# A change to a kernel

A Trainium2 kernel in Tile. Each change is traced through the code before it is run; then its result is given, and at the end why.

## The inputs

From the reference program:

~~~python
D_MODEL = 1024
BATCH = 1
SEQ = 512
DEPTH = 2
GRID_W = 64
PLE_DIM = 256
AB_WIDTH = D_MODEL // 2
NA_HEADS = 8
NA_HEAD_DIM = AB_WIDTH // NA_HEADS
NA_WIN_ROWS = 8
NA_WIN_COLS = 16
S5_GROUP = 16
S5_GROUPS = AB_WIDTH // S5_GROUP
S5_STATE = 64
RET_HEADS = 4
RET_QK_DIM = D_MODEL // RET_HEADS
RET_V_DIM = 2 * RET_QK_DIM
RET_CHUNK = 128
ROPE_BASE = 10000.0
D_FF = 2816
CONV_W = 3
N_EVEN = (DEPTH + 1) // 2
N_ODD = DEPTH // 2
EPS = 1e-6
kernel_name = 'hybrid_natten_s5_retnet_encoder'
F32 = jnp.float32
~~~

The reference program's inputs, by name, type and shape:

~~~text
x: float32 [1, 512, 1024]
p: float32 [2, 1, 512, 256]
ab_norm: float32 [1, 1024]
ab_w_in: float32 [1, 1024, 2048]
na_rpb: float32 [1, 8, 15, 31]
s5_lambda_re: float32 [1, 2, 32, 64]
s5_lambda_im: float32 [1, 2, 32, 64]
s5_log_dt: float32 [1, 2, 32]
s5_b_re: float32 [1, 2, 32, 64, 16]
s5_b_im: float32 [1, 2, 32, 64, 16]
s5_c_re: float32 [1, 2, 32, 16, 64]
s5_c_im: float32 [1, 2, 32, 16, 64]
s5_d: float32 [1, 512]
s5_w_glu: float32 [1, 512, 512]
s5_b_glu: float32 [1, 512]
ab_w_out: float32 [1, 1024, 1024]
ret_norm: float32 [1, 1024]
ret_w_in: float32 [1, 1024, 6144]
ret_decay: float32 [1, 2, 4]
ret_w_out: float32 [1, 2048, 1024]
ffn_norm: float32 [2, 1024]
ffn_w_up: float32 [2, 1024, 5632]
ffn_conv_w: float32 [2, 3, 5632]
ffn_conv_b: float32 [2, 5632]
ffn_w_down: float32 [2, 2816, 1024]
ple_norm: float32 [2, 1024]
ple_w_gate: float32 [2, 1024, 1024]
ple_w_proj: float32 [2, 256, 1024]
final_norm: float32 [1024]
~~~

## The kernel

This version passes the check below. Parts that the changes do not touch are left out, as marked.

~~~python
from contextlib import ExitStack
import concourse.bass as bass
import concourse.tile as tile
from concourse import mybir
from concourse._compat import with_exitstack
F32 = mybir.dt.float32
F32R = mybir.dt.float32r
ACTF = mybir.ActivationFunctionType
ALU = mybir.AluOpType
AX = mybir.AxisListType
D = 1024
S = 512
KD = D // 128
FF = 2816
KF = FF // 128
EPS = 1e-6
PI = 3.1415925
TWO_PI = 6.283185307179586
C1 = 6.28125
C2 = 0.0019350051879882812
C3 = TWO_PI - C1 - C2
MAGIC = 12582912.0
V_NORM = {"ab": 0, "ret": 8, "ffn0": 16, "ffn1": 24, "ple0": 32, "ple1": 40, "fin": 48}
V_BGLU = 56
V_DEC = 60
V_CW = 68
V_CB = V_CW + 264
V_LRE = V_CB + 88
V_LIM = V_LRE + 32
V_LDT = V_LIM + 32
NV = V_LDT + 32
NT = 53
RAW_BUFS = 3
SPLIT_BUFS = 4
DMA_AHEAD = 6
SPLIT_AHEAD = 3
GLU_AT = 10
FILL = (0,) + (1,) * 11
W2_K = (0, 0, 0, 1, 1, 2, 2, 2)
W2_A = (1, 1, 1, 1, 1, 1, 1, 1, 0, 0, 0, 0, 0)
CARRY_A = (0, 0, 0, 0, 0, 0, 0, 0, 1, 1, 1, 1, 1)
LOCAL_V = (1, 2, 2, 2)
CARRY_F = (1, 1, 0, 0, 0)
HELD = 5
LAG = 3
HOLD = 2
W1_AT = 4
SQ_LAG = 1
DO_X = (0, 0, 0, 6, 6, 6, 6, 6)
DO_W = 6
PLE_POOL = 3
NOLAG = 7
@with_exitstack
def trunk_kernel(ctx, tc, xn, xp, pT, wts, vec, s5bc, ddiag, bias, cs, dst, ident, out):
    nc = tc.nc
    pe, act, dve, pool = nc.tensor, nc.scalar, nc.vector, nc.gpsimd
    n_chunks = wts.shape[0]
    const = ctx.enter_context(tc.tile_pool(name="const", bufs=1))
    wraw = ctx.enter_context(tc.tile_pool(name="wraw", bufs=RAW_BUFS))
    wspl = ctx.enter_context(tc.tile_pool(name="wspl", bufs=SPLIT_BUFS))
    tp = ctx.enter_context(tc.tile_pool(name="act", bufs=NT))
    pp = ctx.enter_context(tc.tile_pool(name="ps", bufs=8, space=bass.MemoryType.PSUM))
    dp = ctx.enter_context(tc.tile_pool(name="scr", bufs=1, space=bass.MemoryType.DRAM))
    seq = [0]
    extra = [None]
    def T(dt=F32, shape=(128, 512), special=False):
        seq[0] += 1
        if special and extra[0] is not None:
            return extra[0].tile(list(shape), dt, name=f"e{seq[0]}", tag="e")
        return tp.tile(list(shape), dt, name=f"t{seq[0]}", tag="t")
    def PS():
        seq[0] += 1
        return pp.tile([128, 512], F32, name=f"ps{seq[0]}", tag="ps")
    def f(ap):
        return ap.bitcast(F32) if ap.dtype == F32R else ap
    raws, parts, late = {}, {}, []
    st = {"dma": 0, "split": 0, "pos": 0, "cur": -1}
    def w_dma(upto):
        while st["dma"] <= min(upto, n_chunks - 1):
            c = st["dma"]
            raws[c] = wraw.tile([128, 1024], F32, name=f"wr{c}", tag="wr")
            if c > 0:
                nc.sync.dma_start(out=raws[c], in_=wts[c])
            st["dma"] += 1
    def w_split(upto):
        if upto >= n_chunks:
            while late:
                late.pop(0)()
        while st["split"] <= min(upto, n_chunks - 1):
            w_split1(st["split"])
    def w_split1(c):
        w_dma(c)
        raw = raws.pop(c)
        h = wspl.tile([128, 1024], F32R, name=f"wh{c}", tag="wh")
        l = wspl.tile([128, 1024], F32R, name=f"wl{c}", tag="wl")
        act.activation(out=h, in_=raw, func=ACTF.Copy)
        if c < 4:
            dve.tensor_tensor(out=l, in0=raw, in1=f(h), op=ALU.subtract)
        else:
            late.append(lambda: dve.tensor_tensor(out=l, in0=raw, in1=f(h), op=ALU.subtract))
            if len(late) > 1:
                late.pop(0)()
        parts[c] = (h, l)
        st["split"] += 1
        w_dma(c + RAW_BUFS)
    def weights(n=1):
        c, o = divmod(st["pos"], 8)
        if c != st["cur"]:
            st["cur"] = c
            parts.pop(c - 1, None)
            w_split(c + SPLIT_AHEAD)
        st["pos"] += n
        h, l = parts[c]
        return h[:, 128 * o:128 * (o + n)], l[:, 128 * o:128 * (o + n)]
    def mm3(ps, lhs, rhs, start, stop):
        pe.matmul(out=ps, lhsT=lhs[1], rhs=rhs[0], start=start, stop=False)
        pe.matmul(out=ps, lhsT=lhs[0], rhs=rhs[0], start=False, stop=False)
        pe.matmul(out=ps, lhsT=lhs[0], rhs=rhs[1], start=False, stop=stop)
    def proj(xs):
        ps = PS()
        for k, x in enumerate(xs):
            mm3(ps, weights(), x, k == 0, k == len(xs) - 1)
        return ps
    def proj2(xs):
        pss = [PS(), PS()]
        ws = [[weights() for _ in range(KD)]]
        c = st["cur"]
        w_split(c + 1)
        h, l = parts[c + 1]
        ws.append([(h[:, 128 * k:128 * k + 128], l[:, 128 * k:128 * k + 128]) for k in range(KD)])
        order = [(i, k) for i in range(2) for k in range(KD - HOLD)]
        order += [(i, k) for k in range(KD - HOLD, KD) for i in range(2)]
        for i, k in order:
            mm3(pss[i], ws[i][k], xs[k], k == 0, k == KD - 1)
        weights(8)
        return pss
    def tt(eng, out, a, b, op):
        eng.tensor_tensor(out=out, in0=a, in1=b, op=op)
    def split(src, scale=None, low=None, special=False):
        h, l = T(F32R, special=special), T(F32R, special=special)
        low = low or dve
        if scale is None:
            act.activation(out=h, in_=src, func=ACTF.Copy)
            low.tensor_tensor(out=l, in0=src, in1=f(h), op=ALU.subtract)
        else:
            act.activation(out=h, in_=src, func=ACTF.Copy, scale=scale)
            dve.scalar_tensor_tensor(out=l, in0=src, scalar=scale, in1=f(h), op0=ALU.mult, op1=ALU.subtract)
        return h, l
    ones = const.tile([128, 128], F32, name="ones")
    mhalf = const.tile([128, 4], F32, name="mhalf")
    vecs = const.tile([128, NV], F32, name="vecs")
    idn = const.tile([128, 128], F32, name="idn")
    nvec = const.tile([128, KD], F32, name="nvec")
    def vcol(i):
        return vecs[:, i:i + 1]
    class SumSq:
        def __init__(self, eng=None):
            self.slow = self.quick = self.last = None
            self.eng = eng or pool
        def add(self, x, fast=False, last=False, sq=False):
            t = T()
            if fast or last:
# ... lines 163 to 165 left out
                elif self.quick is None:
                    self.quick = t
                else:
                    tt(dve, self.quick, self.quick, t, ALU.add)
            else:
                if sq:
                    act.activation(out=t, in_=x, func=ACTF.Square)
                else:
                    tt(pool, t, x, x, ALU.mult)
                if self.slow is None:
                    self.slow = t
                else:
                    tt(self.eng, self.slow, self.slow, t, ALU.add)
        def parts(self):
            p = [t for t in (self.slow, self.quick) if t is not None]
            if len(p) == 2:
                tt(dve, p[0], p[0], p[1], ALU.add)
            return p[:1] + ([self.last] if self.last is not None else [])
    nrm = ctx.enter_context(tc.tile_pool(name="nrm", bufs=2))
    def rsqrt(r, v, half):
        tt(pool, r, v, half, ALU.pow)
        tt(dve, v, v, r, ALU.mult)
        tt(dve, v, v, r, ALU.mult)
        dve.tensor_scalar(v, v, -0.5, 1.5, ALU.mult, ALU.add)
        tt(dve, r, r, v, ALU.mult)
    class Rstd:
        def __init__(self, ss, n):
            ps = PS()
            parts = ss.parts()
            for j in range(4):
                for i, t in enumerate(parts):
                    pe.matmul(out=ps[:, j:j + 1], lhsT=t[:, 128 * j:128 * j + 128], rhs=ones[:, 0:1],
                              start=i == 0, stop=i == len(parts) - 1)
            r = nrm.tile([128, 4], F32, name=f"r{seq[0]}", tag="r")
            v = nrm.tile([128, 4], F32, name=f"v{seq[0]}", tag="v")
            dve.tensor_scalar(v, ps[:, 0:4], 1.0 / n, EPS, ALU.mult, ALU.add)
            rsqrt(r, v, mhalf)
            self.col = r
        def spread(self):
            pr = PS()
            for j in range(4):
                pe.transpose(out=pr[:, 128 * j:128 * j + 128], in_=self.col[:, j:j + 1].to_broadcast([128, 128]),
                             identity=idn)
            self.row = T()
            act.activation(out=self.row, in_=pr, func=ACTF.Copy)
    def norm_in(x, key, k):
        return split(x, scale=vcol(V_NORM[key] + k))
    class Next:
        def __init__(self, key, fast=(KD - 2, KD - 1)):
            self.key, self.ss, self.xg, self.x, self.late = key, SumSq(), [], [], []
            self.fast = fast
        def push(self, x):
            k = len(self.x)
            self.x.append(x)
            if self.key == "fin":
                act.activation(out=self.full[:, k], in_=x, func=ACTF.Copy, scale=vcol(V_NORM["fin"] + k))
            else:
                h, l = T(F32R), T(F32R)
                g = vcol(V_NORM[self.key] + k)
                act.activation(out=h, in_=x, func=ACTF.Copy, scale=g)
                self.xg.append((h, l))
                self.late.append(lambda: dve.scalar_tensor_tensor(
                    out=l, in0=x, scalar=g, in1=f(h), op0=ALU.mult, op1=ALU.subtract))
                while len(self.late) > (1 if k < NOLAG else 0):
                    self.late.pop(0)()
            self.ss.add(x, fast=k in self.fast, last=k == KD - 1 and self.key == "fin")
    pj_scr = dp.tile([2, KD, 128, 512], F32, name="pj_scr")
    def mixer0():
        ph = ExitStack()
        sp = ph.enter_context(tc.tile_pool(name="m0", bufs=1))
        XV = sp.tile([128, 2, 64, 32], F32, name="XV")
        Tm = sp.tile([128, 32, 128], F32, name="Tm")
        U = sp.tile([128, 32, 64], F32, name="U")
        u_scr = dp.tile([4, 128, 8, 8, 8], F32, name="u_scr")
        k_scr = dp.tile([16, 32, 15, 16], F32, name="k_scr")
# ... lines 241 to 243 left out
        nc.sync.dma_start(out=nvec, in_=vec[:, 0:KD])
        nc.sync.dma_start(out=raws[0][:, 0:512], in_=wts[0][:, 0:512])
        nc.sync.dma_start(out=xt[1], in_=xp[1])
        nc.sync.dma_start(out=raws[0][:, 512:1024], in_=wts[0][:, 512:1024])
        svec = sp.tile([128, 96], F32, name="svec")
        nc.sync.dma_start(out=svec, in_=vec[:, V_LRE:V_LRE + 96])
# ... lines 250 to 263 left out
        dve.memset(ones, 1.0)
        act.activation(out=mhalf, in_=ones[:, 0:4], func=ACTF.Copy, scale=-0.5)
        bre, bim, cre, cim = braw
        sm = {}
        def small(name, n=32):
            sm[name] = sp.tile([128, n], F32, name="sm_" + name)
            return sm[name]
        def ts(o, a, s1, s2=None, op0=ALU.mult, op1=None):
            if s2 is None:
                dve.tensor_scalar(o, a, s1, None, op0)
            else:
                dve.tensor_scalar(o, a, s1, s2, op0, op1)
        pwr = sp.tile([128, 9, 32], F32, name="pwr")
        pwi = sp.tile([128, 9, 32], F32, name="pwi")
        p1r = sp.tile([128, 32, 8], F32, name="p1r")
        p1i = sp.tile([128, 32, 8], F32, name="p1i")
        p2r = sp.tile([128, 8, 32], F32, name="p2r")
        p2i = sp.tile([128, 8, 32], F32, name="p2i")
        MA = sp.tile([128, 2, 32], F32, name="MA")
        MB = sp.tile([128, 2, 32], F32, name="MB")
        ta, tb = small("ta", 128), small("tb", 128)
        todo = []
        def q(fn, *a, **kw):
            todo.append(lambda: fn(*a, **kw))
        def do(n):
            while todo and n > 0:
                todo.pop(0)()
                n -= 1
        def prep_small():
# ... lines 293 to 329 left out
            for have in (1, 2, 4):
# ... lines 331 to 341 left out
                q(tt, dve, pwi[:, 1 + have:1 + have + n, :], x, y, ALU.add)
            lo, hi = slice(0, 64), slice(64, 128)
            for src, a, b in ((pwr, p1r, p2r), (pwi, p1i, p2i)):
                av = a.rearrange("p g j -> p j g")
# ... lines 346 to 352 left out
        def v16(t):
            return t.rearrange("p (g h) -> p g h", h=16)
        def prep_b():
            fr = sm["fr"].rearrange("p (g o) -> p g o", o=1).to_broadcast([128, 32, 16])
            fi = sm["fi"].rearrange("p (g o) -> p g o", o=1).to_broadcast([128, 32, 16])
            for name, x, y, op in (("r", bre, bim, ALU.subtract), ("i", bim, bre, ALU.add)):
                bb[name] = T()
                t1 = T()
                tt(dve, v16(bb[name]), v16(x), fr, ALU.mult)
                tt(dve, v16(t1), v16(y), fi, ALU.mult)
                tt(dve, bb[name], bb[name], t1, op)
# ... lines 364 to 379 left out
        w1pre = {}
        def outer(eng, q, pr, pi, br, bi, op, order="j h"):
            gs = slice(4 * q, 4 * q + 4)
            hj = order == "h j"
            sh = [128, 4, 16, 8] if hj else [128, 4, 8, 16]
            def pw(t):
                if hj:
                    return t[:, gs, :].rearrange("p g (o j) -> p g o j", o=1).to_broadcast(sh)
                return t[:, :, gs].rearrange("p j (g o) -> p g j o", o=1).to_broadcast(sh)
            def bc(t):
                if hj:
                    return v16(t)[:, gs, :].rearrange("p g (h o) -> p g h o", o=1).to_broadcast(sh)
                return v16(t)[:, gs, :].rearrange("p g (o h) -> p g o h", o=1).to_broadcast(sh)
            a, b = T(), T()
            av, bv = (t.rearrange("p (g x y) -> p g x y", g=4, x=sh[2]) for t in (a, b))
            tt(eng, av, pw(pr), bc(br), ALU.mult)
            tt(eng, bv, pw(pi), bc(bi), ALU.mult)
            tt(eng, a, a, b, op)
            return a
        def prep_w1(q, c):
            eng = dve
            if c == "r":
                w1pre[c, q] = outer(eng, q, p1r, p1i, bb["r"], bb["i"], ALU.subtract, "h j")
            else:
                w1pre[c, q] = outer(eng, q, p1r, p1i, bb["i"], bb["r"], ALU.add, "h j")
        def trans_w1(q, c):
            src = w1pre.pop((c, q))
            ps = PS()
            for g in range(4):
                pe.transpose(out=ps[:, 128 * g:128 * g + 128], in_=src[:, 128 * g:128 * g + 128], identity=idn)
            w1t[c, q] = T()
            act.activation(out=w1t[c, q], in_=ps, func=ACTF.Copy)
        w2 = {}
        def prep_w2(q, c):
            eng = dve
            if c == "r":
                w2[c, q] = outer(eng, q, p2r, p2i, cre, cim, ALU.add)
            else:
                w2[c, q] = outer(eng, q, p2r, p2i, cim, cre, ALU.subtract)
        def strips(q):
            ps = PS()
            for n, c in enumerate(("r", "i")):
                for i in range(4):
                    g = 4 * q + i
                    pe.matmul(out=ps[32 * i:32 * i + 32, 0:128],
                              lhsT=bb[c, g // 16][:, g % 16].rearrange("p d h -> p (d h)"),
                              rhs=w2[c, q][:, 128 * i:128 * i + 128], start=n == 0, stop=n == 1)
            act.activation(out=Tm[:, q, :], in_=ps[:, 0:128], func=ACTF.Copy)
        def strips0():
            ps = PS()
            for b in range(4):
                bs = slice(128 * b, 128 * b + 128)
                pe.matmul(out=ps[:, bs], lhsT=bb["r"][:, bs], rhs=cre[:, bs], start=True, stop=False)
                pe.matmul(out=ps[:, bs], lhsT=bb["i"][:, bs], rhs=cim[:, bs], start=False, stop=True)
            t = T()
            tt(dve, t, ps, ddg, ALU.add)
            tv = t.rearrange("p (b g n) -> p b g n", b=4, n=16)
            kv = k_scr.rearrange("h (b g) l n -> h b g l n", g=8)
            for g in range(8):
                nc.sync.dma_start(out=kv[:, :, g, 7, :], in_=tv[16 * g:16 * g + 16, :, g, :])
        def toeplitz():
            kv = k_scr.rearrange("h (q i) l n -> i h q (l n)", i=4)
            for i in range(4):
                nc.sync.dma_start(out=kv[i, :, :, 128:240], in_=Tm[32 * i:32 * i + 16, 0:8, 0:112])
                nc.sync.dma_start(out=kv[i, :, :, 0:112], in_=Tm[32 * i + 16:32 * i + 32, 0:8, 16:128])
            ks = k_scr.rearrange("h g l n -> h g (l n)")
            for j in range(8):
                nc.sync.dma_start(out=Tm[j::8], in_=ks[:, :, 16 * (7 - j):16 * (7 - j) + 128])
        ss = SumSq(dve)
        xg = []
        raw = raws.pop(0)
        h = wspl.tile([128, 1024], F32R, name="wh0", tag="wh")
        l = wspl.tile([128, 1024], F32R, name="wl0", tag="wl")
# ... lines 453 to 457 left out
        for k in range(KD):
            xg.append(split(xt[k], scale=nvec[:, k:k + 1]))
            do(DO_X[k])
            if k < 2:
                p = slice(512 * k, 512 * k + 512)
                act.activation(out=h[:, p], in_=raw[:, p], func=ACTF.Copy)
                dve.tensor_tensor(out=l[:, p], in0=raw[:, p], in1=f(h[:, p]), op=ALU.subtract)
            if k == W1_AT:
                w_split(1)
            if k >= SQ_LAG:
                ss.add(xt[k - SQ_LAG], sq=True)
        for k in range(KD - SQ_LAG, KD):
            ss.add(xt[k], sq=True)
        up = []
        def u_out(m):
            t = T()
            tt(dve, t.rearrange("p (j r c) -> p j r c", j=8, r=8),
               up[m].rearrange("p (c j r) -> p j r c", c=8, j=8),
               rr.rearrange("p (c j r) -> p j r c", c=8, j=8), ALU.mult)
            nc.sync.dma_start(out=u_scr[m].rearrange("p j r c -> p (j r c)"), in_=t)
            nc.sync.dma_start(out=U[:, 8 * m:8 * m + 8, :], in_=u_scr[m].rearrange("(g h) j r c -> (h j) g (r c)", h=16))
# ... lines 479 to 495 left out
        def states(c, b):
            ps = PS()
            pw = ps.rearrange("p (c g) -> p g c", g=8)
            for i in range(8):
                g = 8 * b + i
                pe.matmul(out=pw[:, i, :],
                          lhsT=w1t["ri"[c], g // 4][:, 128 * (g % 4):128 * (g % 4) + 128],
                          rhs=U[:, g, :], start=True, stop=True)
            pv = ps.rearrange("p (c g) -> p c g", g=8)
            act.activation(out=XV[0:64, c, :, 8 * b:8 * b + 8], in_=pv[0:64], func=ACTF.Copy)
            act.activation(out=XV[64:128, c, ::-1, 8 * b:8 * b + 8], in_=pv[64:128], func=ACTF.Copy)
        def after_trans(q):
            trans_w1(q, "r")
            trans_w1(q, "i")
            if q % 2 == 1:
                states(0, q // 2)
                states(1, q // 2)
        w2_at, st_at = [0], [0]
        def next_w2(n):
            for _ in range(n):
                if w2_at[0] < 16:
                    prep_w2(w2_at[0] // 2, "ri"[w2_at[0] % 2])
                    w2_at[0] += 1
        def next_strips():
            if st_at[0] < 8 and ("i", st_at[0]) in w2:
                strips(st_at[0])
                st_at[0] += 1
                if st_at[0] == 8:
                    toeplitz()
        X5 = XV.rearrange("p c (s j) g -> p c s j g", j=8)
        work = {"local": [], "carry": []}
        chunk = {}
        def run(what, n):
            for _ in range(min(n, len(work[what]))):
                work[what].pop(0)()
        def prep_chunk():
            A, B = (t.rearrange("p (c j g) -> p c j g", c=2, j=8) for t in (T(), T()))
            dve.tensor_copy(A[:, 0, 0, :], pwr[:, 8, :])
            dve.tensor_copy(B[:, 1, 0, :], pwi[:, 8, :])
            for n in (1, 2, 4):
                ar, ai = A[:, 0, 0:n, :], B[:, 1, 0:n, :]
                mr = A[:, 0, n - 1:n, :].to_broadcast([128, n, 32])
                mi = B[:, 1, n - 1:n, :].to_broadcast([128, n, 32])
                x = ta[:, 0:32 * n].rearrange("p (a b) -> p a b", b=32)
                y = tb[:, 0:32 * n].rearrange("p (a b) -> p a b", b=32)
                tt(dve, x, ar, mr, ALU.mult)
                tt(dve, y, ai, mi, ALU.mult)
                tt(dve, A[:, 0, n:2 * n, :], x, y, ALU.subtract)
                tt(dve, x, ar, mi, ALU.mult)
                tt(dve, y, ai, mr, ALU.mult)
                tt(dve, B[:, 1, n:2 * n, :], x, y, ALU.add)
            act.activation(out=A[:, 1], in_=A[:, 0], func=ACTF.Copy)
            act.activation(out=B[:, 0], in_=B[:, 1], func=ACTF.Copy, scale=-1.0)
            chunk["A"], chunk["B"] = A, B
        def local(j):
            sh = [128, 2, 8, 32]
            a, b = (t.rearrange("p (c s g) -> p c s g", c=2, s=8) for t in (T(), T()))
            def m(t):
                return t.rearrange("p c (o g) -> p c o g", o=1).to_broadcast(sh)
            tt(dve, a, X5[:, :, :, j - 1, :], m(MA), ALU.mult)
            tt(dve, b, X5[:, ::-1, :, j - 1, :], m(MB), ALU.mult)
            tt(dve, a, a, X5[:, :, :, j, :], ALU.add)
            tt(dve, X5[:, :, :, j, :], a, b, ALU.add)
        def carry(s):
            sh = [128, 2, 8, 32]
            a, b = (t.rearrange("p (c j g) -> p c j g", c=2, j=8) for t in (T(), T()))
            tt(dve, a, X5[:, :, s - 1, 7:8, :].to_broadcast(sh), chunk["A"], ALU.mult)
            tt(dve, b, X5[:, ::-1, s - 1, 7:8, :].to_broadcast(sh), chunk["B"], ALU.mult)
            tt(dve, a, a, X5[:, :, s], ALU.add)
            tt(dve, X5[:, :, s], a, b, ALU.add)
        for k in range(1, 8):
            work["local"].append(lambda k=k: local(k))
            work["carry"].append(lambda k=k: carry(k))
        qt, kt = [], []
        for n in range(8):
            if n < 7:
                prep_w1(n + 1, "r")
                prep_w1(n + 1, "i")
            if n == 2:
                prep_blk()
            ps = proj(xg) if n else q0
            t = T()
            if n < 4:
                dve.scalar_tensor_tensor(out=t, in0=ps, scalar=0.125, in1=rr, op0=ALU.mult, op1=ALU.mult)
                qt.append(t)
            else:
                tt(dve, t, ps, rr, ALU.mult)
                kt.append(t)
            if n:
                after_trans(n - 1)
# ... lines 586 to 589 left out
        def fk_load(i):
            fk[i] = [T(), T()]
            for k in range(2):
                nc.sync.dma_start(out=fk[i][k], in_=pT[i, k])
        bts = {}
        def bias_load(h):
            if h < 8:
                bts[h] = T()
                nc.sync.dma_start(out=bts[h], in_=bias[h])
        pv = [PS() for _ in range(4)]
        for kp in range(4):
            for i in range(2):
                k = 2 * kp + i
                w = weights(4)
                for j in range(4):
                    js = slice(128 * j, 128 * j + 128)
                    mm3(pv[j], (xg[k][0][:, js], xg[k][1][:, js]), w, k == 0, k == KD - 1)
            if kp < 2:
                bias_load(kp)
            if kp == 1:
                fk_load(0)
            if kp == 3:
                fk[0] = [split(t) for t in fk[0]]
            run("local", LOCAL_V[kp])
        vt = []
        for j in range(4):
            t = T()
            act.activation(out=t, in_=pv[j], func=ACTF.Copy, scale=rc[:, j:j + 1])
            vt.append(t)
        del xg
        qe = []
        for i in range(4):
            t = sp.tile([128, 128], F32, name=f"qe{i}")
            act.activation(out=t[:, 0:64], in_=qt[i][:, 0:64], func=ACTF.Copy)
            act.activation(out=t[:, 64:128], in_=qt[i][:, 448:512], func=ACTF.Copy)
            qe.append(t)
        mx = sp.tile([128, 8, 4], F32, name="mx")
        sums = sp.tile([128, 8, 4], F32, name="sums")
        P2 = {}
        PTs = {}
        def scores(h):
            rows = slice(64 * (h % 2), 64 * (h % 2) + 64)
            q, k = qt[h // 2], kt[h // 2]
            bt = bts.pop(h)
            bias_load(h + 2)
            for half in range(2):
                ps = PS()
                for i in range(2):
                    b = 2 * half + i
                    if b < 3:
                        lhs, rhs = q[rows, 64 + 128 * b:192 + 128 * b], k[rows, 128 * b:128 * b + 256]
                    else:
                        lhs, rhs = qe[h // 2][rows], k[rows].rearrange("p (a t) -> p a t", t=128)[:, ::3, :]
                    pe.matmul(out=ps[:, 256 * i:256 * i + 256], lhsT=lhs, rhs=rhs, start=True, stop=True)
                P = T()
                for i in range(2):
                    b = 2 * half + i
                    v = 256 * (b == 3)
                    dve.tensor_tensor_reduce(out=P[:, 256 * i:256 * i + 256], in0=ps[:, 256 * i:256 * i + 256],
                                             in1=bt[:, v:v + 256], scale=-1.0, scalar=3e38, op0=ALU.add,
                                             op1=ALU.min, accum_out=mx[:, h, b:b + 1])
                    act.activation(out=P[:, 256 * i:256 * i + 256], in_=P[:, 256 * i:256 * i + 256], func=ACTF.Exp,
                                   scale=-1.0, bias=mx[:, h, b:b + 1], accum_out=sums[:, h, b:b + 1])
                P2[h, half] = P
        def scale(h):
            for half in range(2):
                P = P2[h, half]
                dve.reciprocal(out=sums[:, h, 2 * half:2 * half + 2], in_=sums[:, h, 2 * half:2 * half + 2])
                sc = sums[:, h, 2 * half:2 * half + 2].rearrange("p (a o) -> p a o", o=1).to_broadcast([128, 2, 256])
                Pv = P.rearrange("p (a k) -> p a k", a=2)
                tt(dve, Pv, Pv, sc, ALU.mult)
        def transp(h):
            for half in range(2):
                P = P2.pop((h, half))
                ps = PS()
                for i in range(4):
                    pe.transpose(out=ps[:, 128 * i:128 * i + 128], in_=P[:, 128 * i:128 * i + 128], identity=idn)
                t = T()
                act.activation(out=t, in_=ps, func=ACTF.Copy)
                PTs[h, half] = t
        def values(m):
            ps = PS()
            for half in range(2):
                for i in range(2):
                    b = 2 * half + i
                    for n in range(2):
                        for e in range(2):
                            h = 2 * m + e
                            ov = ps[64 * e:64 * e + 64, :].rearrange("p (r c) -> p c r", c=64)
                            if b < 3:
                                o, j = ov[:, 8 + 16 * b:24 + 16 * b, :], b + n
                            else:
                                o, j = ov.rearrange("p (a e) r -> p a e r", e=8)[:, ::7], 3 * n
                            pe.matmul(out=o, lhsT=vt[j][:, 64 * h:64 * h + 64],
                                      rhs=PTs[h, half][:, 256 * i + 128 * n:256 * i + 128 * n + 128],
                                      start=n == 0, stop=n == 1)
            for e in range(2):
                for half in range(2):
                    PTs.pop((2 * m + e, half))
            h_, l_ = T(F32R), T(F32R)
            act.activation(out=h_, in_=ps, func=ACTF.Copy)
            tt(dve, l_, ps, f(h_), ALU.subtract)
            mix.append((h_, l_))
        kept = []
        def keep():
            i, n, t = kept.pop(0)
            nc.sync.dma_start(out=pj_scr[i, n], in_=t)
        fills = [(i, n) for i in range(2) for n in range(KD)]
        def fill(count):
            for _ in range(min(count, len(fills))):
                i, n = fills.pop(0)
                if i == 0 and n == 4:
                    fk[1] = [split(t) for t in fk[1]]
                ps = proj(fk[i])
                t = T()
                act.activation(out=t, in_=ps, func=ACTF.Copy)
                kept.append((i, n, t))
                if len(kept) > 1:
                    keep()
        mix = []
        xr = []
        def x_load(n):
            for k in range(len(xr), len(xr) + n):
                x = T()
                nc.sync.dma_start(out=x, in_=xn[k])
                xr.append(x)
        for step in range(10 + LAG):
            if step < 8:
                scores(step)
            if LAG <= step < 8 + LAG:
                transp(step - LAG)
            next_w2(W2_A[step])
            if step == 2:
                fk_load(1)
            if step == 6:
                prep_chunk()
            if step < 8:
                scale(step)
            run("carry", CARRY_A[step])
            if step >= LAG + 2 and (step - LAG) % 2 == 0:
                values((step - LAG) // 2 - 1)
            next_strips()
            if step < len(FILL):
                fill(FILL[step])
            if step >= 9:
                x_load(2)
        fill(16)
        keep()
        fk.clear()
        while st_at[0] < 8:
            next_w2(2)
            next_strips()
        def first_half(n, between=None):
            ps = PS()
            for k in range(4):
                mm3(ps, weights(), mix[k], k == 0, k == 3)
                if between:
                    between(k)
            tt(dve, xr[n], ps, xr[n], ALU.add)
        sph = {}
        def phases(b):
            gs = slice(8 * b, 8 * b + 8)
            for c in range(2):
                t = T()
                v = t.rearrange("p (g c) -> p g c", c=64)
                eng = dve
                eng.memset(v[0:64, :, 0:1], 0.0)
                eng.memset(v[64:128, :, 63:64], 0.0)
                act.activation(out=v[0:64, :, 1:64], in_=XV[0:64, c, 0:63, gs].rearrange("p c g -> p g c"),
                               func=ACTF.Copy)
                act.activation(out=v[64:128, :, 0:63], in_=XV[64:128, c, 62::-1, gs].rearrange("p c g -> p g c"),
                               func=ACTF.Copy)
                sph[b, c] = v
        flat = XV.rearrange("p a b c -> p (a b c)")
        G = flat[:, 0:2048].rearrange("p (m j i n) -> p m j i n", m=2, j=8, n=16)
        YG = flat[:, 2048:4096].rearrange("p (f i c) -> p f i c", f=4, i=8)
        yps = {}
        def y_mm(m, i):
            if i % 4 == 0:
                yps["ps"] = PS()
            ps = yps["ps"]
            for n in range(3):
                for e in range(2):
                    b = 2 * m + e
                    g = 8 * b + i
                    ws = slice(128 * (g % 4), 128 * (g % 4) + 128)
                    pe.matmul(out=ps[64 * e:64 * e + 64, 128 * (i % 4):128 * (i % 4) + 128],
                              lhsT=U[:, g, :] if n == 0 else sph[b, n - 1][:, i, :],
                              rhs=Tm[:, g, :] if n == 0 else w2["ri"[n - 1], g // 4][:, ws],
                              start=n == 0, stop=n == 2)
            if i % 4 == 3:
                act.activation(out=G[:, m, :, i - 3:i + 1, :].rearrange("p j i n -> p i j n"),
                               in_=ps.rearrange("p (i j n) -> p i j n", i=4, n=16), func=ACTF.Gelu)
        def y_out(m):
            for jh in range(2):
                ps = PS()
                for j in range(4):
                    pe.transpose(out=ps[:, 128 * j:128 * j + 128],
                                 in_=G[:, m, 4 * jh + j].rearrange("p i n -> p (i n)"), identity=idn)
                for e in range(2):
                    src = ps.rearrange("p (j e c) -> p j e c", j=4, e=2)[:, :, e, :]
                    if e == 0:
                        act.activation(out=YG[:, 2 * m + e, 4 * jh:4 * jh + 4, :], in_=src, func=ACTF.Copy)
                    else:
                        dve.tensor_copy(YG[:, 2 * m + e, 4 * jh:4 * jh + 4, :], src)
        for n in range(HELD):
            run("carry", CARRY_F[n])
            first_half(n)
        for b in range(4):
            phases(b)
        first_half(HELD)
        for m in range(2):
            for i in range(8):
                y_mm(m, i)
        y_out(0)
        first_half(HELD + 1)
        y_out(1)
        ygs = [split(YG[:, b].rearrange("p i c -> p (i c)")) for b in range(4)]
        first_half(7)
        mix5 = []
        for n in range(4):
            ps = proj(ygs)
            t = T()
            act.activation(out=t, in_=ps, func=ACTF.Sigmoid, bias=vcol(V_BGLU + n))
            tt(dve, t, t, YG[:, n].rearrange("p i c -> p (i c)"), ALU.mult)
            h_, l_ = T(F32R), T(F32R)
            tv = t.rearrange("p (i c) -> p i c", i=8)
            hv = h_.rearrange("p (c i) -> p i c", i=8)
            act.activation(out=hv, in_=tv, func=ACTF.Copy)
            tt(dve, l_.rearrange("p (c i) -> p i c", i=8), tv, f(hv), ALU.subtract)
            mix5.append((h_, l_))
        ph.close()
        nx = Next("ffn0", fast=(1, 3, 5, 6, 7))
        for n in range(KD):
            ps = proj(mix5)
            x = T()
            tt(dve, x, ps, xr[n], ALU.add)
            nx.push(x)
        return nx
    def ffn(i, cur, key):
        ph = ExitStack()
        sp = ph.enter_context(tc.tile_pool(name=f"ff{i}", bufs=1))
        extra[0] = ph.enter_context(tc.tile_pool(name=f"fe{i}", bufs=20))
        pads = [sp.tile([128, 514], F32, name=f"pad{j}") for j in range(4)]
        for t in pads:
            pool.memset(t[:, 0:514:513], 0.0)
        hid = []
        st_ = None
        for m in range(KF):
            cc = []
            if m == 0:
# ... lines 841 to 843 left out
                st_.spread()
            else:
                pss = pre or [proj(cur.xg)]
                pss.append(proj(cur.xg))
                pre = None
            for half in range(2):
                ps = pss[half]
                t = pads[(2 * m + half) % 4]
                j = 22 * half + m
                tt(dve, t[:, 1:513], ps, st_.row, ALU.mult)
                c = T()
                cw = V_CW + 132 * i
                act.activation(out=c, in_=t[:, 1:513], func=ACTF.Identity, scale=vcol(cw + 44 + j),
                               bias=vcol(V_CB + 44 * i + j))
                dve.scalar_tensor_tensor(out=c, in0=t[:, 0:512], scalar=vcol(cw + j), in1=c, op0=ALU.mult, op1=ALU.add)
# ... lines 859 to 861 left out
            act.activation(out=cc[1], in_=cc[1], func=ACTF.Gelu)
            tt(pool, cc[0], cc[0], cc[1], ALU.mult)
            use = m < 10
            h, l = T(F32R, special=use), T(F32R, special=use)
            act.activation(out=h, in_=cc[0], func=ACTF.Copy)
            tt(pool, l, cc[0], f(h), ALU.subtract)
            hid.append((h, l))
        cur.xg = None
# ... lines 870 to 879 left out
    def ple(i, cur, key):
        ph = ExitStack()
        nx = Next(key)
        if key == "fin":
            nx.full = ph.enter_context(tc.tile_pool(name="fin", bufs=1)).tile([128, KD, 512], F32, name="full")
        prj = []
        def load():
            t = T()
            nc.sync.dma_start(out=t, in_=pj_scr[i, len(prj)])
            prj.append(t)
        sig = {}
        def gated(n, psg):
            t = T()
            tt(dve, t, psg, st_.row, ALU.mult)
            act.activation(out=t, in_=t, func=ACTF.Sigmoid)
            sig[n] = t
        def finish(n):
            t = sig.pop(n)
            tt(pool if n < PLE_POOL else dve, t, t, prj[n], ALU.mult)
            x = T()
            tt(dve, x, t, cur.x[n], ALU.add)
            nx.push(x)
        load()
        load()
        gs = proj2(cur.xg)
        st_ = Rstd(cur.ss, D)
        load()
        gs.append(proj(cur.xg))
        st_.spread()
        for n in range(3):
            gated(n, gs[n])
        finish(0)
        finish(1)
        for n in range(3, KD):
# ... lines 914 to 918 left out
            finish(n - 1)
        else:
            finish(KD - 1)
        ph.close()
        return nx
    def last_out(cur, prj, row, nx, before):
        ws = [weights() for _ in range(KD)]
        g = vcol(V_NORM["fin"] + KD - 1)
        cut = [slice(0, 256), slice(256, 512)]
        pss = [PS(), PS()]
        def gate(hh):
            for k in range(KD):
                mm3(pss[hh][:, 0:256], ws[k], (cur.xg[k][0][:, cut[hh]], cur.xg[k][1][:, cut[hh]]), k == 0, k == KD - 1)
        xl, sq = nx.full[:, KD - 1], T()
        va = nrm.tile([128, 4], F32, name="va", tag="r")
# ... lines 934 to 936 left out
        parts = nx.ss.parts()
        psa = PS()
        for j in range(4):
            for i, t in enumerate(parts):
                pe.matmul(out=psa[:, j:j + 1], lhsT=t[:, 128 * j:128 * j + 128], rhs=ones[:, 0:1],
                          start=i == 0, stop=i == len(parts) - 1)
        dve.tensor_scalar(va, psa[:, 0:4], 1.0 / D, EPS, ALU.mult, ALU.add)
        turned, rs = {}, {}
        def turn(ks, js):
            for j in js:
                for k in ks:
                    if (j, k // 4) not in turned:
                        turned[j, k // 4] = PS()
                    pe.transpose(out=turned[j, k // 4][:, 128 * (k % 4):128 * (k % 4) + 128],
                                 in_=nx.full[:, k, 128 * j:128 * j + 128], identity=idn)
        def value(hh):
            cs = cut[hh]
            t = T()[:, 0:256]
            x = xl[:, cs]
            tt(dve, t, pss[hh][:, 0:256], row[:, cs], ALU.mult)
            act.activation(out=t, in_=t, func=ACTF.Sigmoid)
            tt(dve, t, t, prj[:, cs], ALU.mult)
            tt(dve, x, t, cur.x[KD - 1][:, cs], ALU.add)
            act.activation(out=sq[:, cs], in_=x, func=ACTF.Square)
            act.activation(out=x, in_=x, func=ACTF.Copy, scale=g)
        def factor(hh):
            ps = PS()
            for j in range(2):
                js = slice(256 * hh + 128 * j, 256 * hh + 128 * j + 128)
                pe.matmul(out=ps[:, j:j + 1], lhsT=sq[:, js], rhs=ones[:, 0:1], start=True, stop=True)
            v = nrm.tile([128, 2], F32, name=f"vl{hh}", tag="vl")
            r = nrm.tile([128, 2], F32, name=f"rl{hh}", tag="rl")
            dve.scalar_tensor_tensor(out=v, in0=ps[:, 0:2], scalar=1.0 / D, in1=va[:, 2 * hh:2 * hh + 2],
                                     op0=ALU.mult, op1=ALU.add)
            rsqrt(r, v, mhalf[:, 0:2])
            rs[hh] = r
        def write(hh):
            for i in range(2):
                j = 2 * hh + i
                for p in range(2):
                    o = T()
                    if p == 0:
                        act.activation(out=o, in_=turned[j, p], func=ACTF.Copy, scale=rs[hh][:, i:i + 1])
                    else:
                        dve.tensor_scalar(o, turned[j, p], rs[hh][:, i:i + 1], None, ALU.mult)
                    nc.sync.dma_start(out=out[128 * j:128 * j + 128, 512 * p:512 * p + 512], in_=o)
# ... lines 983 to 988 left out
    def retention(cur, key):
        ph = ExitStack()
        sp = ph.enter_context(tc.tile_pool(name="rt", bufs=1))
        sp2 = ph.enter_context(tc.tile_pool(name="rt2", bufs=2))
        extra[0] = ph.enter_context(tc.tile_pool(name="rte", bufs=16))
        dpos = sp.tile([128, 896], F32, name="dpos")
        dneg = sp.tile([128, 896], F32, name="dneg")
        nc.sync.dma_start(out=dpos, in_=dst[0])
        nc.sync.dma_start(out=dneg, in_=dst[1])
        cosr, sinr = T(special=True), T(special=True)
        nc.sync.dma_start(out=cosr, in_=cs[0])
        nc.sync.dma_start(out=sinr, in_=cs[1])
        lg = sp.tile([128, 8], F32, name="lg")
# ... lines 1002 to 1007 left out
        def gated(h, sg, ss):
            hs = []
            def one():
                hs.append(Rstd(ss, 512))
            def two():
                hs[0].spread()
                for e in range(4):
                    tt(dve, sg[e], sg[e], hs[0].row, ALU.mult)
                    ys[4 * h + e] = split(sg[e], low=pool, special=4 * h + e < 7)
            return one, two
        for h in range(4):
            strip = sp2.tile([128, 896], F32, name=f"strip{h}", tag="strip")
            act.activation(out=strip, in_=dpos, func=ACTF.Copy, scale=lg[:, h:h + 1])
            dve.scalar_tensor_tensor(out=strip, in0=dneg, scalar=lg[:, 4 + h:5 + h], in1=strip, op0=ALU.mult, op1=ALU.add)
            act.activation(out=strip, in_=strip, func=ACTF.Exp)
            qk = []
            for w in range(2):
                if st_ is None:
# ... lines 1026 to 1030 left out
                    tt(dve, sinr, sinr, st_.row, ALU.mult)
                else:
                    ps = pre or [proj(xg)]
                    ps.append(proj(xg))
# ... lines 1035 to 1037 left out
                for (c0, c1, op) in ((cosr, sinr, ALU.subtract), (sinr, cosr, ALU.add)):
                    a, b = T(), T()
                    tt(dve, a, ps[0], c0, ALU.mult)
                    tt(dve, b, ps[1], c1, ALU.mult)
                    tt(pool, a, a, b, op)
                    qk.append(split(a, low=pool))
            pv = [PS() for _ in range(4)]
            for k in range(KD):
                w = weights(4)
# ... lines 1047 to 1101 left out
def _arrays(np, a):
    f4 = np.float32
    def nat(w):
        k, n = w.shape
        t = w.reshape(k // 128, 128, n // 128, 128).transpose(2, 0, 1, 3)
        return t.reshape(-1, 128, 128)
    def wide(w):
        k, n = w.shape
        t = w.reshape(k // 128, 128, n // 128, 128).transpose(0, 2, 1, 3)
        return t.reshape(-1, 128, 128)
# ... lines 1112 to 1115 left out
    def ffn(i):
        up = nat(a["ffn_w_up"][i]).reshape(2, 22, 8, 128, 128).transpose(1, 0, 2, 3, 4).reshape(-1, 128, 128)
        return [up, nat(a["ffn_w_down"][i])]
    def ple(i):
        return [nat(a["ple_w_gate"][i])]
# ... lines 1121 to 1126 left out
    wts = np.ascontiguousarray(flat.reshape(-1, 8, 128, 128).transpose(0, 2, 1, 3).reshape(-1, 128, 1024))
# ... lines 1128 to 1131 left out
    def cols(v):
        return v.reshape(-1, 128).T
    def rep(v):
        return np.broadcast_to(v.reshape(1, -1), (128, v.size))
    def states(v):
        return v.transpose(0, 2, 1).reshape(128, 32)
# ... lines 1138 to 1156 left out
    for var, (qc, kc) in enumerate(((np.arange(8, 24), np.arange(32)),
                                    (np.r_[0:8, 56:64], np.r_[0:16, 48:64]))):
        q_c, q_r = np.repeat(qc, 8), np.tile(np.arange(8), 16)
        k_c, k_r = np.repeat(kc, 8), np.tile(np.arange(8), 32)
# ... lines 1161 to 1172 left out
def kernel(**inputs):
# ... lines 1174 to 1180 left out
    for name, v in arrays.items():
        feed[f"in_{name}_dram"] = v
        args.append(nc.dram_tensor(f"in_{name}_dram", v.shape, F32, kind="ExternalInput").ap())
    args.append(nc.dram_tensor("out_0_dram", (S, D), F32, kind="ExternalOutput").ap())
# ... lines 1185 to 1190 left out
~~~

## The check

Each version is built for the chip and then run in the instruction-level simulator with its race detector on. The run must end, and the outputs must be finite and agree with the reference within bounds. A version can fail by a data race, a semaphore race, a deadlock, NaN or inf, wrong values, a read of memory that it has not written, or a refusal by the build. The simulator fills memory that was never written with NaN and refuses most reads of bytes that still belong to an earlier tile. Tile gives a tile its slot at its first write; tiles of one tag take their slots in the order in which the code first writes them, while other ready work may be reordered; a deadlock over slots is found when the kernel is built. The race detector takes semaphore waits and drains, with what follows from them, as order. Queue order serves between TensorE's matmuls and transposes, except in the row-tile case below; on another engine it does not order a compute instruction's write after an earlier compute instruction's read, whatever the distance. It also counts as data races, when nothing orders them, two engines on one PSUM bank and 32-partition quadrant, reads included; two matmuls from different row tiles of one tiling mode into one bank and quadrant; and two Pool instructions in which different Q7 cores both read or both write the same 16 partitions, the cores being counted from each operand's start partition. A wait on an engine's compute instruction covers its earlier compute instructions. Most reads of SBUF or PSUM bytes last written under another tensor's name are refused, padding included.

## Change 1, to the kernel above

~~~diff
--- before.py
+++ after.py
@@ -38,9 +38,8 @@
 FILL = (0,) + (1,) * 11
 W2_K = (0, 0, 0, 1, 1, 2, 2, 2)
 W2_A = (1, 1, 1, 1, 1, 1, 1, 1, 0, 0, 0, 0, 0)
-CARRY_A = (0, 0, 0, 0, 0, 0, 0, 0, 1, 1, 1, 1, 1)
+CARRY_A = (0, 0, 0, 0, 0, 0, 0, 1, 1, 1, 2, 2, 0)
 LOCAL_V = (1, 2, 2, 2)
-CARRY_F = (1, 1, 0, 0, 0)
 HELD = 5
 LAG = 3
 HOLD = 2
@@ -50,6 +49,7 @@
 DO_W = 6
 PLE_POOL = 3
 NOLAG = 7
+WL_DMA = (8, 16)
 @with_exitstack
 def trunk_kernel(ctx, tc, xn, xp, pT, wts, vec, s5bc, ddiag, bias, cs, dst, ident, out):
     nc = tc.nc
@@ -94,7 +94,10 @@
         h = wspl.tile([128, 1024], F32R, name=f"wh{c}", tag="wh")
         l = wspl.tile([128, 1024], F32R, name=f"wl{c}", tag="wl")
         act.activation(out=h, in_=raw, func=ACTF.Copy)
-        if c < 4:
+        if WL_DMA[0] <= c < WL_DMA[1]:
+            act.activation(out=l, in_=raw, func=ACTF.Copy, scale=-1.0)
+            pool.dma_start(out=l, in_=wts[c], accum_op=ALU.add)
+        elif c < 4:
             dve.tensor_tensor(out=l, in0=raw, in1=f(h), op=ALU.subtract)
         else:
             late.append(lambda: dve.tensor_tensor(out=l, in0=raw, in1=f(h), op=ALU.subtract))
@@ -627,20 +630,27 @@
         sums = sp.tile([128, 8, 4], F32, name="sums")
         P2 = {}
         PTs = {}
-        def scores(h):
-            rows = slice(64 * (h % 2), 64 * (h % 2) + 64)
-            q, k = qt[h // 2], kt[h // 2]
+        sps = {}
+        def scores(m):
+            for half in range(2):
+                for e in range(2):
+                    sps[2 * m + e, half] = PS()
+                for i in range(2):
+                    b = 2 * half + i
+                    for e in range(2):
+                        rows = slice(64 * e, 64 * e + 64)
+                        q, k = qt[m], kt[m]
+                        if b < 3:
+                            lhs, rhs = q[rows, 64 + 128 * b:192 + 128 * b], k[rows, 128 * b:128 * b + 256]
+                        else:
+                            lhs, rhs = qe[m][rows], k[rows].rearrange("p (a t) -> p a t", t=128)[:, ::3, :]
+                        pe.matmul(out=sps[2 * m + e, half][:, 256 * i:256 * i + 256], lhsT=lhs, rhs=rhs,
+                                  start=True, stop=True)
+        def soft(h):
             bt = bts.pop(h)
             bias_load(h + 2)
             for half in range(2):
-                ps = PS()
-                for i in range(2):
-                    b = 2 * half + i
-                    if b < 3:
-                        lhs, rhs = q[rows, 64 + 128 * b:192 + 128 * b], k[rows, 128 * b:128 * b + 256]
-                    else:
-                        lhs, rhs = qe[h // 2][rows], k[rows].rearrange("p (a t) -> p a t", t=128)[:, ::3, :]
-                    pe.matmul(out=ps[:, 256 * i:256 * i + 256], lhsT=lhs, rhs=rhs, start=True, stop=True)
+                ps = sps.pop((h, half))
                 P = T()
                 for i in range(2):
                     b = 2 * half + i
@@ -715,13 +725,15 @@
                 xr.append(x)
         for step in range(10 + LAG):
             if step < 8:
-                scores(step)
+                if step % 2 == 0:
+                    scores(step // 2)
+                soft(step)
             if LAG <= step < 8 + LAG:
                 transp(step - LAG)
             next_w2(W2_A[step])
             if step == 2:
                 fk_load(1)
-            if step == 6:
+            if step == 5:
                 prep_chunk()
             if step < 8:
                 scale(step)
@@ -733,6 +745,22 @@
                 fill(FILL[step])
             if step >= 9:
                 x_load(2)
+        sph = {}
+        def phases(b):
+            gs = slice(8 * b, 8 * b + 8)
+            for c in range(2):
+                t = T()
+                v = t.rearrange("p (g c) -> p g c", c=64)
+                eng = dve
+                eng.memset(v[0:64, :, 0:1], 0.0)
+                eng.memset(v[64:128, :, 63:64], 0.0)
+                act.activation(out=v[0:64, :, 1:64], in_=XV[0:64, c, 0:63, gs].rearrange("p c g -> p g c"),
+                               func=ACTF.Copy)
+                dve.tensor_copy(v[64:128, :, 0:63], XV[64:128, c, 62::-1, gs].rearrange("p c g -> p g c"))
+                sph[b, c] = v
+        for b in range(4):
+            phases(b)
+            fill(1)
         fill(16)
         keep()
         fk.clear()
@@ -746,20 +774,6 @@
                 if between:
                     between(k)
             tt(dve, xr[n], ps, xr[n], ALU.add)
-        sph = {}
-        def phases(b):
-            gs = slice(8 * b, 8 * b + 8)
-            for c in range(2):
-                t = T()
-                v = t.rearrange("p (g c) -> p g c", c=64)
-                eng = dve
-                eng.memset(v[0:64, :, 0:1], 0.0)
-                eng.memset(v[64:128, :, 63:64], 0.0)
-                act.activation(out=v[0:64, :, 1:64], in_=XV[0:64, c, 0:63, gs].rearrange("p c g -> p g c"),
-                               func=ACTF.Copy)
-                act.activation(out=v[64:128, :, 0:63], in_=XV[64:128, c, 62::-1, gs].rearrange("p c g -> p g c"),
-                               func=ACTF.Copy)
-                sph[b, c] = v
         flat = XV.rearrange("p a b c -> p (a b c)")
         G = flat[:, 0:2048].rearrange("p (m j i n) -> p m j i n", m=2, j=8, n=16)
         YG = flat[:, 2048:4096].rearrange("p (f i c) -> p f i c", f=4, i=8)
@@ -793,10 +807,7 @@
                     else:
                         dve.tensor_copy(YG[:, 2 * m + e, 4 * jh:4 * jh + 4, :], src)
         for n in range(HELD):
-            run("carry", CARRY_F[n])
             first_half(n)
-        for b in range(4):
-            phases(b)
         first_half(HELD)
         for m in range(2):
             for i in range(8):
~~~

### Trace

1. The hunks in order.
- Constants: `CARRY_A` becomes `(0,0,0,0,0,0,0,1,1,1,2,2,0)` and `CARRY_F` goes. This touches `work["carry"]` and `XV`.
- `WL_DMA = (8, 16)` is new.
- `w_split1`: for chunks 8 to 15, `l` (tag `wl`, `[128, 1024]` F32R) is written by a ScalarE copy with scale -1, then by a GpSimd accumulating DMA from `wts[c]`.
- `scores` now takes a head pair `m` and four `PS()` tiles (tag `ps`, 8 slots). `soft(h)` holds the softmax part.
- Step loop: `scores` runs on even steps, `soft` on every step below 8, and `prep_chunk` moves to step 5.
- `phases` moves ahead of `fill(16)`, interleaved with `fill(1)`. One ScalarE copy becomes `dve.tensor_copy`. Eight tiles of tag `t` are written earlier.
- The old `phases` and `run("carry", CARRY_F[n])` are removed.

2. Carries. `work["carry"]` holds 7 items. The old counts give 5 + 2 = 7, and the new ones give 1+1+1+2+2 = 7, at steps 7 to 11. `chunk["A"]` is set at step 5, before the first `carry` at step 7. `LOCAL_V` sums to 7, so all locals precede. `phases` reads `XV` after the loop, with carry 7 already traced at step 11.

3. The accumulating DMA, legality. The Trainium skill, "DMA: Bandwidth & Descriptors", states that accumulate and cast are both GpSimd-queue features, and that a float32r destination always casts. `pool.dma_start` is the GpSimd queue, so each feature alone is on the right engine. Here `wts` is F32 and `l` is F32R, so one DMA both casts and accumulates. Whether the two combine, the Trainium skill does not say. The question stays open and is not counted as a fault. The row is 1024 contiguous elements on 128 partitions, each named once.

4. The accumulating DMA, values and order. `act.activation(out=l, in_=raw, func=ACTF.Copy, scale=-1.0)` writes into an F32R tile, as the copy into `h` does. If that write rounds and the rounding is symmetric in sign, `l` holds `-h`. The DMA then adds `wts[c]`, the bytes `raw` was loaded from, which gives `raw - h`, the old low part. If it does not round, `h = raw` and `l = 0`, matching the old subtraction again. The DMA reads and writes `l`, a Tile tile, so it waits on the activation, and matmuls reading `l` wait on the DMA.

5. The `late` list. Does skipping the branch strand a pending subtraction? Split 4 appends (length 1). Splits 5, 6 and 7 each append and pop the previous one, so after split 7 the list holds the lambda that writes `wl7`. Splits 8 to 15 take the new branch and neither append nor pop. The flush `if upto >= n_chunks` fires only at the end of the weights, which include the FFN chunks and lie far beyond 16. The next pop comes at split 16, reached when `weights` enters chunk 13 (`w_split(c + SPLIT_AHEAD)`). Before the change, split 8 popped it on entry to chunk 5.

6. The readers of `wl7`. `weights` enters chunk 7 at `st["pos"]` = 56 and returns slices of `parts[7]`. Every consumer goes through `mm3`, which reads both halves: `lhsT=lhs[1]` in `proj`, `rhs=rhs[1]` in the `pv` loop. These matmuls are traced on chunk 7, six chunks before the write of `wl7` is traced. Tile draws dependencies from traced history, so the read has no writer to wait on. The tile takes its slot at its first write, which comes after the reads. This is a read of a tile never written, in every schedule.

7. Do slots jam at build first? Three tags carry the stranded lambda.
- Tag `wr` has 3 slots. `raw7` is held until the late subtraction. The loads of `raw8` onward rotate in the other two slots, each released after its two ScalarE copies. That rotation can proceed.
- Tag `wl` has 4 slots. The first writes in code order are `wl8` to `wl15`, then `wl7`, then `wl15`'s successors. `wl8` is written at split 8 with `wl4` to `wl6` possibly live, and `wl9` needs `wl4` released, whose readers precede.
- The late lambda also reads `wh7`, so `wh7` holds one of 4 `wh` slots until that subtraction runs.

8. The `wh` rotation, with `wh7` pinned and three slots free. On entry to chunk 8, split 11 is traced, with `wh8`, `wh9` and `wh10` live beside `wh7`. `wh11` needs `wh8` released, which follows the chunk 8 matmuls. In the passing code `wh11` takes the slot of `wh7`, freed after chunk 7. Now the ScalarE copy into `wh11` is traced before the chunk 8 matmuls and must wait for them. Those matmuls need a PSUM slot and `wh8`, `wl8`, all written earlier, and the scheduler may reorder other ready ScalarE work around the stalled copy. A cycle is therefore possible through PSUM evacuations but is not forced by the printed lines.

9. A further link: the write of `wl7` needs a `wl` slot and comes after `wl15` in tag order. If the chunk 7 matmuls had to wait for that slot, TensorE order would close a cycle: `wl12` needs `wl8` released, and its readers follow chunk 7. How the builder treats a read of a slotless tile is not shown, so this may surface as a build refusal or a deadlock, and the verdict does not rest on it.

10. New `scores`. `e = 0` uses partitions 0 to 63 and `e = 1` uses 64 to 127, which are different row tiles, now adjacent on TensorE. They write `sps[2m, half]` and `sps[2m+1, half]`, separate live tiles and so separate banks. Within one bank both matmuls come from the same row tile. The collision that the Trainium skill, "PSUM — Partial Sum Buffer", describes for row tiles does not arise. At step 0, four banks are taken and `soft(0)` frees two. The two odd-head banks wait for step 1, while `transp` (2), `values` (1), `strips` (1) and `fill` (1) each release after their own last reader. `soft(7)` pops the last pair, written at step 6.

11. Moved `phases`. Both memsets and both copies cover all 64 columns of each partition half. The DVE copy reads and writes partitions 64 to 127, with disjoint tiles. `G` overwrites `XV` only in `y_mm`, after these reads. The fills sum to 11 in the loop plus 4 plus 1, so the weight order holds. The eight `sph` tiles live longer among 53 `t` slots. The total depends on `prep_blk` and other lines that are left out.

12. Weighing. The stranded write of `wl7` is certain: chunk 7's matmuls read a tile with no earlier writer. A slot deadlock from pinned `wh7` or slotless `wl7`, and a refusal of the cast-with-accumulate DMA, would be met earlier but are only possible on the printed lines. The forecast is failure by a read of unwritten memory, with deadlock and build refusal as close alternatives.

Verdict before the run: it reads memory that it has not written, or goes out of bounds (chance of passing: 3 in 100).

### Result

The version read memory that it had not written, or went out of bounds.

~~~text
RuntimeError: Attempt to read data for sbuf tensor wl7_439 (id: 105) accessed memory that's potentially conflicting with
  - wl8_517 (line 95, id: 122)
~~~

## Trying a fix

Steps 5 and 6 found this fault. In the message, `wl7_439` (id 105) is the tile read before its deferred subtraction, and `wl8_517` (id 122, allocated at line 95) owns the conflicting bytes. The new branch must drain `late` before it first writes its own `l`.

~~~diff
--- before.py
+++ after.py
@@ -96,4 +96,6 @@
         act.activation(out=h, in_=raw, func=ACTF.Copy)
         if WL_DMA[0] <= c < WL_DMA[1]:
+            while late:
+                late.pop(0)()
             act.activation(out=l, in_=raw, func=ACTF.Copy, scale=-1.0)
             pool.dma_start(out=l, in_=wts[c], accum_op=ALU.add)
~~~

Split 8 now writes `wl7` on entry to chunk 5, ahead of `wl8` and of the chunk 7 matmuls, as before the change. `late` stays empty until split 16, whose subtraction split 17 pops, so `wh7` and `raw7` are no longer pinned. No tile is added. The first fault may still hide a wrong value or a race in the casting and accumulating DMA, or one in the moved work; the code shows none, so a pass is likelier. Chance of passing: 80 in 100.

The patched version passed the check.

The run confirms that draining `late` at split 8 ends the failure; the patched version was not run on a chip. The patch cures the fault and keeps all of the change. The requirement above, "must drain `late` before it first writes its own `l`", is too strong: a drain at the end of the same branch would still be traced on entry to chunk 5. The moved `phases` and the accumulating DMA were run only together.

## Why change 1 failed

The rule comes from the code: a deferred write counts for a reader only if it is traced before that reader, and a queued lambda is traced only when something pops it. Before the change every split from 5 on popped its predecessor's subtraction, ahead of the matmuls that needed it. A chip would be harmed too (not run): the code leaves the matmuls a low part that is not chunk 7's, though the size of the error is not shown.

The trace in hindsight. The forecast was right. Steps 5 and 6 decided it, and they hold. Steps 7 to 9 left a deadlock or refusal open as a guess about the builder; the build completed, and the repair unpins `wh7`, so the patched version lacks that risk. Step 3's cast-with-accumulate doubt is settled for the build and simulator only: the patched version keeps that DMA; on a chip, not run. Step 11 rested on left-out lines for the `t` slot total.

To carry over. When a new branch bypasses code that both appends to and pops a list of deferred writes, run the list by hand across the branch boundary. Check that the last queued write is still traced before the first read of its tile.
